# A change to a kernel

A Trainium2 kernel in Tile. Each change is traced through the code before it is run; then its result is given, and at the end why.

## The inputs

From the reference program:

~~~python
D_MODEL = 1024
BATCH = 1
SEQ = 1024
DEPTH = 1
DA_HEADS = 8
DA_HEAD_DIM = 64
DA_V_DIM = 2 * DA_HEAD_DIM
DA_QK_WIDTH = DA_HEADS * 2 * DA_HEAD_DIM
DA_V_WIDTH = DA_HEADS * DA_V_DIM
DA_Q_BLOCK = 128
SSD_D_INNER = 2 * D_MODEL
SSD_HEAD_DIM = 64
SSD_HEADS = SSD_D_INNER // SSD_HEAD_DIM
SSD_GROUPS = 4
SSD_HEADS_PER_GROUP = SSD_HEADS // SSD_GROUPS
SSD_D_STATE = 128
SSD_BC_WIDTH = SSD_GROUPS * SSD_D_STATE
SSD_XBC_WIDTH = SSD_D_INNER + 2 * SSD_BC_WIDTH
SSD_CONV = 4
SSD_CHUNK = 256
DT_MIN = 0.001
DT_MAX = 0.1
N_BRANCHES = 2
IN_SPLITS = (DA_QK_WIDTH, DA_QK_WIDTH, DA_V_WIDTH, SSD_D_INNER, SSD_XBC_WIDTH, SSD_HEADS, N_BRANCHES * D_MODEL)
IN_WIDTH = sum(IN_SPLITS)
PEER_N_KEYS = 128
PEER_N_EXPERTS = PEER_N_KEYS * PEER_N_KEYS
PEER_HEADS = 8
PEER_TOPK = 16
PEER_QUERY_DIM = 256
PEER_HALF_DIM = PEER_QUERY_DIM // 2
PEER_TOKEN_BLOCK = 512
ALPHA = (2 * DEPTH) ** 0.25
BETA = (8 * DEPTH) ** -0.25
EPS = 1e-5
~~~

The reference program's inputs, by name, type and shape:

~~~text
x: float32 [1, 1024, 1024]
c: float32 [1, 1024]
w_ada: float32 [1, 1024, 6144]
b_ada: float32 [1, 6144]
w_in: float32 [1, 1024, 10272]
conv_w: float32 [1, 4, 3072]
conv_b: float32 [1, 3072]
dt_bias: float32 [1, 32]
a_log: float32 [1, 32]
d_skip: float32 [1, 32]
ssd_norm_w: float32 [1, 2048]
lambda_q1: float32 [1, 64]
lambda_k1: float32 [1, 64]
lambda_q2: float32 [1, 64]
lambda_k2: float32 [1, 64]
da_subln_w: float32 [1, 128]
w_attn_branch: float32 [1, 1024, 1024]
w_ssd_branch: float32 [1, 2048, 1024]
w_out: float32 [1, 1024, 1024]
ln1_g: float32 [1, 1024]
ln1_b: float32 [1, 1024]
peer_w_query: float32 [1, 1024, 2048]
peer_sub_keys: float32 [1, 2, 128, 128]
peer_u: float32 [1, 16384, 1024]
peer_v: float32 [1, 16384, 1024]
ln2_g: float32 [1, 1024]
ln2_b: float32 [1, 1024]
~~~

## The kernel

This version passes the check below. Parts that the changes do not touch are left out, as marked.

~~~python
import math
from collections import deque
from contextlib import ExitStack
from itertools import chain, islice
from types import SimpleNamespace
import concourse.bass as bass
import concourse.tile as tile
from concourse import mybir
from concourse.masks import make_identity
F32 = mybir.dt.float32
F32R = mybir.dt.float32r
I32 = mybir.dt.int32
BF16 = mybir.dt.bfloat16
U32 = mybir.dt.uint32
# ... lines 15 to 17 left out
P = 128
D = 1024
T = 1024
TH = 512
KD = 8
HEADS = 8
# ... lines 24 to 29 stand in the diff
BIG = 1.0e30
ROW_LEN = [16 // (i + 1) for i in range(8)]
ROW_OFF = [sum(ROW_LEN[:i]) for i in range(8)]
def bcast_rows(ap, offset, n, parts=P):
# ... lines 34 to 50 stand in the diff
        self.ctx = ctx
    def setup(self):
        nc, tc, a, ctx = self.nc, self.tc, self.a, self.ctx
        self.dr = ctx.enter_context(tc.tile_pool(name="dr", bufs=1, space=bass.MemoryType.DRAM))
        self.ps = ctx.enter_context(tc.tile_pool(name="ps", bufs=2, space=bass.MemoryType.PSUM))
        cp, dr = self.cp, self.dr
        self.silu_c()
        self.ident = cp.tile([P, P], F32, name="ident")
        make_identity(nc, self.ident)
        self.ones = cp.tile([P, 1], F32, name="ones")
        nc.vector.memset(self.ones, 1.0)
        self.sel_last = cp.tile([P, P], F32, name="sel_last")
# ... lines 63 to 67 left out
        self.dist = cp.tile([P, T], F32, name="dist")
# ... lines 69 to 76 left out
        self.tri = cp.tile([P, 384], F32, name="tri")
        nc.vector.memset(self.tri, 1.0)
        for lo in (0, 256):
            nc.gpsimd.affine_select(
                self.tri[:, lo : lo + P], self.tri[:, lo : lo + P], pattern=[[1, P]],
                compare_op=ALU.is_ge, fill=0.0, base=0, channel_multiplier=-1,
            )
        self.iota_c = cp.tile([P, P], F32, name="iota_c")
        nc.gpsimd.iota(
# ... lines 86 to 91 stand in the diff
        self.v_d = dr.tile([HEADS, P, 4, P], F32, name="v_d")
        self.state_d = dr.tile([GROUPS, P, 512], F32, name="state_d")
        self.m_d = dr.tile([2, P, KD, TH], F32, name="m_d")
        self.b_d = dr.tile([2, P, KD, TH], F32, name="b_d")
# ... lines 96 to 101 stand in the diff
            for hb in range(2) for t in range(self.few[hb], 4)
        }
    def parameters(self):
        nc, a, cp = self.nc, self.a, self.cp
        def put(dst, src):
            i = nc.sync.dma_start(dst, src)
            self.behind(i.ins, self.after[i.ins.engine])
        def load(name, shape, src):
            t = cp.tile(shape, F32, name=name)
# ... lines 111 to 114 left out
        self.ln1 = load("ln1", [P, 2, KD], a["ln1"])
# ... lines 116 to 124 left out
        self.subln = cp.tile([P, 1], F32, name="sublns")
        nc.vector.tensor_scalar_mul(self.subln, subln, 1.0 - LAMBDA_INIT)
        self.dskip = cp.tile([P, 16], F32, name="dskip")
        ds = a["d_skip"]
        for hf in range(2):
            put(
                self.dskip[hf * 64 : hf * 64 + 64, :],
                bass.AP(tensor=ds.tensor, offset=ds.offset + hf, ap=[[0, 64], [2, 16]]),
            )
        self.neg_a = cp.tile([32, 1], F32, name="neg_a")
        nc.scalar.activation(self.neg_a, a_log, AF.Exp)
        nc.vector.tensor_scalar_mul(self.neg_a, self.neg_a, -1.0)
        lq = self.gp.tile([P, 4, 64], F32, name="lq", tag="val")
        for i in range(4):
            put(lq[:, i, :], bcast_rows(a["lambdas"], i * 64, 64))
        lp = self.gp.tile([P, 2, 64], F32, name="lp", tag="top")
        nc.vector.tensor_tensor(lp, lq[:, 0:2, :], lq[:, 2:4, :], op=ALU.mult)
        ls = cp.tile([P, 2], F32, name="ls")
        nc.vector.tensor_reduce(ls, lp, axis=AX.X, op=ALU.add)
        nc.scalar.activation(ls, ls, AF.Exp)
        self.neg_lam = cp.tile([P, 1], F32, name="neg_lam")
        nc.vector.scalar_tensor_tensor(
            self.neg_lam, ls[:, 1:2], -LAMBDA_INIT, ls[:, 0:1], op0=ALU.add, op1=ALU.subtract
        )
        self.halo = cp.tile([P, 24, 3], F32, name="halo")
        nc.vector.memset(self.halo, 0.0)
    def psum(self, name, tag=None):
        if tag is None:
            self.turn ^= 1
            tag = f"pj{self.turn}"
        return self.ps.tile([P, 512], F32, name=name, tag=tag, bufs=self.banks[tag])
    def two(self, name, shape=(P, 512), dtype=F32):
        return self.mp.tile(list(shape), dtype, name=name, tag="two", bufs=self.n_two)
    def four(self, name, shape=(P, 1024), dtype=F32):
        return self.mp.tile(list(shape), dtype, name=name, tag="four", bufs=self.n_four)
    def wsplit(self, src, kk=KD, scale=None, cols=P, after=None):
        nc, wp = self.nc, self.wp
        raw = wp.tile([P, kk, P], F32, name="wraw", tag="wraw", bufs=3)
        hi = wp.tile([P, kk, P], F32R, name="whi", tag="whi", bufs=2)
        lo = wp.tile([P, kk, P], F32R, name="wlo", tag="wlo", bufs=2)
# ... lines 165 to 167 left out
        if scale is None:
            nc.scalar.copy(hi, raw)
            i = nc.vector.tensor_tensor(lo, raw, hi.bitcast(F32), op=ALU.subtract)
        else:
            nc.scalar.activation(hi, raw, AF.Copy, scale=scale)
            i = nc.vector.scalar_tensor_tensor(
                lo, raw, scale, hi.bitcast(F32), op0=ALU.mult, op1=ALU.subtract
# ... lines 175 to 177 left out
        return hi, lo
    def rsqrt(self, x, pool, name):
        nc = self.nc
        y, t = [pool.tile(list(x.shape), F32, name=name + c, tag=name + c, bufs=2) for c in "yt"]
        nc.vector.tensor_scalar(
            y.bitcast(I32), x.bitcast(I32), -0.5, 1597463007.0, op0=ALU.mult, op1=ALU.add
        )
        for _ in range(3):
            nc.vector.tensor_tensor(t, y, y, op=ALU.mult)
            nc.vector.scalar_tensor_tensor(t, t, -0.5, x, op0=ALU.mult, op1=ALU.mult)
            nc.vector.scalar_tensor_tensor(y, t, 1.5, y, op0=ALU.add, op1=ALU.mult)
        return y
    def split(self, hi, lo, src):
        nc = self.nc
        nc.scalar.copy(hi, src)
        nc.vector.tensor_tensor(lo, src, hi.bitcast(F32), op=ALU.subtract)
    def proj(self, w, r, name, kk=KD, ps=None):
        ps = self.psum(name) if ps is None else ps
        self.projs([w], r, [ps], kk)
        return ps
    def parts(self, w, r, name):
        ps = self.psum(name)
        for k in (0, 3, 6):
            self.projs([w], r, [ps], ks=range(k, min(k + 3, KD)))
# ... lines 202 to 204 left out
    def projs(self, ws, r, pss, kk=KD, ks=None):
# ... lines 206 to 223 left out
    def turned(self, ps, src, inline=False):
        for tt in range(4):
            sl = slice(tt * P, tt * P + P)
            i = self.nc.tensor.transpose(ps[:, sl], src[:, sl], self.ident)
            if inline:
# ... lines 229 to 231 left out
    def silu_c(self):
        nc = self.nc
        self.b_col = self.cp.tile([P, 48], F32, name="b_col")
        self.acc = self.cp.tile([P, 48, 2], F32, name="mod_acc")
        self.mod = self.cp.tile([P, 48], F32, name="mod")
        c, th = self.row("c_row"), self.row("c_th")
        nc.scalar.dma_start(c, bcast_rows(self.a["c"], 0, D))
        nc.scalar.dma_start(self.b_col, self.a["b_col"])
        for lo in (8, 32):
            nc.vector.tensor_scalar_add(self.b_col[:, lo : lo + 8], self.b_col[:, lo : lo + 8], 1.0)
        nc.scalar.activation(th, c, AF.Tanh, scale=0.5)
        self.cs = []
        for i, tag in enumerate(("cand", "ci")):
            self.cs.append(self.gp.tile([P, 512], F32, name="cs", tag=tag, bufs=1))
            sl = slice(i * 512, i * 512 + 512)
            nc.vector.scalar_tensor_tensor(self.cs[i], th[:, sl], 1.0, c[:, sl], op0=ALU.add, op1=ALU.mult)
    def modulation(self, b):
        nc = self.nc
        w = self.row("wada")
# ... lines 251 to 256 left out
        nc.vector.scalar_tensor_tensor(
            self.mod[:, b : b + 1], self.acc[:, b, 0:1], self.b_col[:, b : b + 1], self.acc[:, b, 1:2],
            op0=ALU.add, op1=ALU.add,
        )
        return load
    def modulation_rest(self):
# ... lines 263 to 266 left out
        ps = self.psum("ps_mod2", tag="ms")
        nc.tensor.transpose(ps[:24, :P], self.mod[:, 24:48], self.ident)
        t = self.row("modl")[:24, :P]
        nc.vector.tensor_copy(t, ps[:24, :P])
        nc.sync.dma_start(self.mod_d, t)
        m = self.cp.tile([P, 24], F32, name="mod2")
        nc.vector.tensor_copy(m[:, 0:8], self.mod[:, 16:24])
        nc.vector.tensor_tensor(m[:, 16:24], self.ln1[:, 0, :], self.mod[:, 32:40], op=ALU.mult)
        nc.vector.tensor_tensor(m[:, 8:16], self.ln1[:, 1, :], self.mod[:, 32:40], op=ALU.mult)
        nc.vector.tensor_tensor(m[:, 8:16], m[:, 8:16], self.mod[:, 24:32], op=ALU.add)
        self.mod2 = m
    def row(self, name):
        if self.dp and name == "grow":
            return self.dp.tile([P, D], F32, name=name, tag="row2", bufs=self.n_row2)
# ... lines 281 to 288 stand in the diff
            if not hb:
                loads += [self.modulation(k), self.modulation(8 + k)]
                for i in loads:
                    if self.after:
                        self.behind(i.ins, self.after[i.ins.engine])
                    self.after = {i.ins.engine: i.ins.name}
# ... lines 295 to 297 left out
            if hb:
                nc.vector.tensor_copy(hi[:, k, :], h)
            else:
                nc.scalar.copy(hi[:, k, :], h)
            eng = nc.vector if hb else nc.gpsimd
            eng.tensor_tensor(lo[:, k, :], h, hi[:, k, :].bitcast(F32), op=ALU.subtract)
        return hi, lo
    def qkv(self, hb, h, hT, out):
        nc, a = self.nc, self.a
        q, k, v = self.two("q"), self.two("k"), self.two("v", (P, 4, P))
        if hb + h:
            nc.scalar.copy(q, (yield from self.parts(self.wsplit(a["w_in"][h]), hT, "ps_q")))
            yield 1.4
            nc.scalar.copy(k, (yield from self.parts(self.wsplit(a["w_in"][8 + h]), hT, "ps_k")))
        else:
            pss = [self.psum("ps_q"), self.psum("ps_k")]
            self.projs([self.wsplit(a["w_in"][0]), self.wsplit(a["w_in"][8])], hT, pss)
            nc.scalar.copy(q, pss[0])
            nc.scalar.copy(k, pss[1])
# ... lines 317 to 322 left out
        out.append((q, ks, vs))
        yield 1.4 if hb + h else 10.4
        vT = self.two("vT")
        nc.scalar.copy(vT, (yield from self.parts(self.wsplit(a["w_in"][16 + h]), hT, "ps_vT")))
        yield 1.4
        nc.scalar.copy(v.rearrange("p a b -> p (a b)"), self.turned(self.psum("ps_v", tag="ms"), vT))
# ... lines 329 to 332 left out
    def head(self, hb, h, big, qkv):
        hd = SimpleNamespace(hb=hb, big=big)
# ... lines 335 to 339 left out
        hd.ms = self.mp.tile([P, 4], F32, name="att_m", tag="att_m", bufs=2)
        return hd
    def att_scores(self, u, j):
# ... lines 343 to 345 left out
        if j == 0:
            u.e, u.st = [], self.mp.tile([P, 10], F32, name="att_s", tag="att_s", bufs=6)
# ... lines 348 to 350 left out
        for c0 in range(0, n, 512):
            w = min(512, n - c0)
            sc = self.psum("ps_s", tag="S")
# ... lines 354 to 356 left out
            at = 8 + j if c0 + w < n else j
            nc.vector.tensor_tensor_reduce(
                e[:, c0 : c0 + w], sc[:, :w], hd.bias[:, off + c0 : off + c0 + w], scale=-0.125,
                scalar=low, op0=ALU.add, op1=ALU.min, accum_out=st[:, at : at + 1],
            )
            low = st[:, at : at + 1]
# ... lines 363 to 366 left out
        u.e.append(e)
        if j:
# ... lines 369 to 372 left out
            nc.vector.scalar_tensor_tensor(
                u.e[0][:, :n], e[:, :n], st[:, 6:7], u.e[0][:, :n], op0=ALU.mult, op1=ALU.add
            )
    def att_turn(self, u):
        nc = self.nc
        u.aT = self.four("aT", (P, 8, P))
        for k0 in range(0, u.nk, 4):
            kn = min(4, u.nk - k0)
            ps = self.psum("ps_aT", tag="ms")
            for kt in range(kn):
                nc.tensor.transpose(
                    ps[:, kt * P : kt * P + P], u.e[0][:, (k0 + kt) * P : (k0 + kt + 1) * P], self.ident
                )
            nc.scalar.copy(u.aT[:, k0 : k0 + kn, :].rearrange("p a b -> p (a b)"), ps[:, : kn * P])
    def att_values(self, u):
        nc, hd = self.nc, u.hd
        av = self.psum("ps_av", tag="ms")
# ... lines 390 to 393 left out
        sq = self.mp.tile([P, P], F32, name="att_q", tag="att_q", bufs=2)
# ... lines 395 to 398 left out
    def att_norm(self, hd):
        nc, ms, on = self.nc, hd.ms, hd.on
        nc.vector.tensor_scalar(ms, ms, 1.0 / P, EPS, op0=ALU.mult, op1=ALU.add)
        rs = self.rsqrt(ms, self.mp, "att")
        nc.vector.tensor_tensor(on, on, rs.unsqueeze(2).to_broadcast([P, 4, P]), op=ALU.mult)
    def att_out(self, hd):
        ps = self.psum("ps_oT", tag="ms")
        for qt in range(4):
            self.nc.tensor.transpose(ps[:, qt * P : qt * P + P], hd.on[:, qt, :], self.ident)
        self.split(*hd.big, ps)
    def attention(self, hb, hT, heads, big, start):
# ... lines 410 to 414 left out
        for i in range(4 * HEADS + 1):
            h, qt = divmod(i, 4)
            u = None
            if h < HEADS:
                if qt == 0:
                    while len(heads) <= h:
                        yield from more()
                    hd = self.head(hb, h, big[h], heads[h])
# ... lines 423 to 426 left out
            if qt != 0:
                yield from more()
# ... lines 429 to 434 left out
            if qt != 2:
                yield from more()
# ... lines 437 to 444 left out
            yield from more(99 if qt == 0 else 1)
# ... lines 446 to 451 left out
    def bigs(self, n):
        return [
            [self.bp.tile([P, TH], F32R, name=x, tag=x, bufs=b) for x, b in (("bighi", 8), ("biglo", 9))]
            for _ in range(n)
        ]
    def held(self, tag):
        return self.bp.tile([P, TH], F32, name="held", tag=tag, bufs=8 if tag == "bighi" else 9)
    def join(self, big):
        return _Cat(big, 0), _Cat(big, 1)
    def attn_out(self, hb, hT, big):
        nc, a = self.nc, self.a
        for oc in range(KD):
            th = self.gate_of(64 + oc, hT)
            ps = self.proj(self.wsplit(a["w_attn"][oc], scale=self.subln), self.join(big), "ps_b")
            nc.vector.scalar_tensor_tensor(th, th, 1.0, ps, op0=ALU.add, op1=ALU.mult)
# ... lines 467 to 469 left out
        ps = self.proj(self.wsplit(self.a["w_in"][blk]), hT, "ps_g")
        th = self.two("th")
        self.nc.scalar.activation(th, ps, AF.Tanh, scale=0.5)
        return th
    def ssd_dt(self, hb, hT):
        nc, a = self.nc, self.a
        ps = yield from self.parts(self.wsplit(a["w_dt"], cols=32), hT, "ps_dt")
# ... lines 477 to 499 left out
    def ssd_decays(self, hb, x, cum):
        nc, mp = self.nc, self.mp
        ps = self.psum("ps_dtT", tag="ms")
# ... lines 503 to 512 left out
        ps = self.psum("ps_end", tag="ms")
# ... lines 514 to 536 left out
        ps = yield from self.parts(self.wsplit(a["w_in"][40 + blk]), hT, "ps_x")
# ... lines 538 to 570 left out
        ps = self.psum("ps_bt", tag="ms")
# ... lines 572 to 640 left out
    def ssd_pair(self, heads):
        yp = self.psum("ps_y", tag="S")
        for half, mm in enumerate(heads):
            for i, (o, n, l, r) in enumerate(mm):
                self.nc.tensor.matmul(
                    yp[half * 64 : half * 64 + 64, o : o + n], l, r, start=i == 0, stop=i == len(mm) - 1,
                    skip_group_check=True,
                )
        return yp
    def gate_z(self, blk, hT, th):
        nc = self.nc
        ps = self.proj(self.wsplit(self.a["w_in"][24 + blk]), hT, "ps_z")
        nc.scalar.activation(th, ps, AF.Tanh, scale=0.5)
        nc.vector.scalar_tensor_tensor(th, th, 1.0, ps, op0=ALU.add, op1=ALU.mult)
    def ssd_gate(self, blk, xT, yp, y, zz):
        nc = self.nc
        nc.vector.scalar_tensor_tensor(
            y, xT, self.dskip[:, blk : blk + 1], yp, op0=ALU.mult, op1=ALU.add
# ... lines 659 to 661 left out
    def ssd_squares(self, yq, ssq, pr):
        nc = self.nc
        ps = self.psum("ps_sq", tag="ms")
# ... lines 665 to 669 left out
    def ssd(self, hb, hT, dts, bc, xT):
        big = []
        for g in range(GROUPS):
            zz, ys = [self.held("bighi")], []
# ... lines 674 to 678 left out
            ssq = self.mp.tile([P, 4, 4], F32, name="ssq", tag="ssq", bufs=2)
            nbc, nxT = [], []
            for pr in range(4):
                if pr < 3:
                    zz.append(self.held("bighi"))
# ... lines 684 to 690 left out
                ys.append(self.held("biglo"))
                self.ssd_gate(4 * g + pr, xT[pr], yp, ys[pr], zz[pr])
                yield 4.0
                if g + 1 < GROUPS:
                    for b in ((17 + g,), (21 + g,), (0, 1), (2,))[pr]:
                        if pr < 2:
                            nbc.append((yield from self.conv(hb, b, hT)))
                        else:
                            nxT.append((yield from self.conv(hb, 4 * g + 4 + b, hT)))
                        yield 1.4
            self.ssd_squares(zz[3], ssq, 3)
            big += self.ssd_norm(g, ys, ssq)
            if g + 1 < GROUPS:
                nxT.append((yield from self.conv(hb, 4 * g + 7, hT)))
                yield 1.4
            bc, xT = nbc, nxT
            if g % 2:
                yield from self.ssd_out(hb, g // 2, hT, big)
                big = []
    def ssd_norm(self, g, ys, ssq):
        nc, mp = self.nc, self.mp
        r = mp.tile([P, 4], F32, name="ssd_r", tag="ssd_r", bufs=2)
        nc.vector.tensor_reduce(r, ssq, axis=AX.X, op=ALU.add)
        nc.vector.tensor_scalar(r, r, 1.0 / 512, EPS, op0=ALU.mult, op1=ALU.add)
        r = self.rsqrt(r, mp, "ssd_")
        rb = self.psum("ps_rb", tag="ms")
        for tt in range(4):
            nc.tensor.matmul(
                rb[:, tt * P : tt * P + P], r[:, tt : tt + 1].to_broadcast([P, P]), self.ident, start=True, stop=True
            )
        big = []
        for b, y in enumerate(ys):
# ... lines 723 to 725 left out
            big += self.bigs(1)
            self.split(*big[-1], y)
        return big
    def ssd_out(self, hb, rnd, hT, big):
# ... lines 730 to 732 left out
        for oc in range(KD):
            if rnd:
                if oc + 2 < KD:
                    gates.append(self.gate_of(74 + oc, hT))
# ... lines 737 to 741 left out
            ps = self.proj(self.wsplit(a["w_ssd"][rnd][oc]), self.join(big), "ps_b")
            if rnd:
                nc.vector.tensor_tensor(first, first, ps, op=ALU.add)
                nc.vector.scalar_tensor_tensor(th, th, 1.0, first, op0=ALU.add, op1=ALU.mult)
                nc.vector.tensor_tensor(m, m, th, op=ALU.add)
                ms.append(m)
            else:
                first = self.two("first")
                nc.scalar.copy(first, ps)
# ... lines 751 to 754 left out
    def merged(self):
        nc = self.nc
        big = self.bigs(KD)
        for (hi, lo), m in zip(big, self.ms):
            nc.scalar.activation(hi, m, AF.Copy, scale=0.5)
            nc.vector.scalar_tensor_tensor(lo, m, 0.5, hi.bitcast(F32), op0=ALU.mult, op1=ALU.subtract)
        return big
    def moments(self, vs, pool, name, nb=2):
        nc, n = self.nc, len(vs)
        ag = pool.tile([P, n, 2], F32, name=name + "g", tag=name + "g", bufs=2)
        for i, v in enumerate(vs):
            bn = pool.tile([P, nb, 6], F32, name=name + "s", tag=name + "s", bufs=max(n, 2))
            for c in range(nb):
                nc.vector.bn_stats(bn[:, c, :], v[:, c * D // nb : (c + 1) * D // nb])
# ... lines 769 to 772 left out
    def post_norm(self, hb, mg, fill):
        nc, a, mp = self.nc, self.a, self.mp
        v = [self.four("v") for _ in range(4)]
        for tt in range(4):
            t0 = hb * TH + tt * P
            nc.sync.dma_start(v[tt], a["x"][t0 : t0 + P, :])
        o = []
        for oc in range(KD + 1):
            new = {0: (0, 1), 1: (), KD: ()}.get(oc, (oc,))
            ps = [self.psum("ps_o") for _ in new]
            self.projs([self.wsplit(a["w_out"][n]) for n in new], self.join(mg), ps)
            for n, x in zip(new, ps):
                o.append(self.two("o"))
                nc.scalar.activation(o[n], x, AF.Copy, scale=self.mod2[:, n : n + 1])
            if oc == KD:
                yield from islice(fill, 1)
            if oc:
                ps = self.turned(self.psum("ps_ot", tag="ms"), o[oc - 1], inline=True)
                for tt in range(4):
                    vc = v[tt][:, (oc - 1) * P : oc * P]
                    nc.vector.scalar_tensor_tensor(
                        vc, vc, ALPHA, ps[:, tt * P : tt * P + P], op0=ALU.mult, op1=ALU.add
                    )
            yield 5.2
        big = self.bigs(KD)
        mean, rs = self.moments(v, mp, "ln1", 4)
        off = mp.tile([P, 4], F32, name="ln1o", tag="ln1o", bufs=2)
# ... lines 800 to 810 left out
        yield from islice(fill, 5)
        for b in range(KD):
            ps = self.psum("ps_hT", tag="ms")
            for tt in range(4):
                i = nc.tensor.transpose(ps[:, tt * P : tt * P + P], v[tt][:, b * P : b * P + P], self.ident)
# ... lines 816 to 819 left out
            if b % 2:
                nc.vector.tensor_scalar(h, ps, scale, shift, op0=ALU.mult, op1=ALU.add)
            else:
                nc.scalar.activation(h, ps, AF.Identity, scale=scale, bias=shift)
            self.split(*big[b], h)
            yield 1.0
            if b in (2, 4, 6):
                yield from islice(fill, 1)
        yield from fill
        rows = []
        for src, off in ((a["ln1_g"], 0), (a["ln1_b"], 0), (self.mod_d, D), (self.mod_d, 0)):
            rows.append(self.row("lnr"))
            nc.sync.dma_start(rows[-1], bcast_rows(src, off, D))
        self.late = v, rows
# ... lines 834 to 840 stand in the diff
                    nc.gpsimd.dma_start(self.h2s_d[part][:, k, :], big[k][part][:, g0:])
    def rows_out(self, hb):
        nc = self.nc
        v, rows = self.late
        for tt in range(4):
            sl = slice(hb * TH + tt * P, hb * TH + tt * P + P)
            nc.vector.tensor_tensor(v[tt], v[tt], rows[0], op=ALU.mult)
            nc.vector.tensor_tensor(v[tt], v[tt], rows[1], op=ALU.add)
            nc.sync.dma_start(self.x1_d[sl, :], v[tt])
            if tt < self.few[hb]:
                h2 = self.row("h2")
                nc.vector.tensor_tensor(h2, v[tt], rows[2], op=ALU.mult)
                nc.vector.tensor_tensor(h2, h2, rows[3], op=ALU.add)
                nc.sync.dma_start(self.h2_d[sl, :], h2)
            yield
    def first_half(self):
# ... lines 857 to 865 stand in the diff
        nc.vector.max(val[:, 0:8], src)
        nc.vector.max_index(idx[:, 0:8], val[:, 0:8], src)
        nc.vector.match_replace(work, val[:, 0:8], src, -3.0e38)
        nc.vector.max(val[:, 8:16], work)
        nc.vector.max_index(idx[:, 8:16], val[:, 8:16], work)
    def scores(self, hb, hT):
        nc, a = self.nc, self.a
        rows = self.rows_out(hb)
        q, copies = [], [None, None]
        for hj in range(17):
            if hj >= 2:
                next(rows, None)
            new = {0: (0, 1), 1: (), 16: ()}.get(hj, (hj,))
            ps = [self.psum("ps_pq") for _ in new]
            self.projs([self.wsplit(a["w_query"][n], after=copies[-2]) for n in new], hT, ps)
            for x in ps:
                q.append(self.two("pq"))
                copies.append(nc.vector.tensor_copy(q[-1], x).ins.name)
            if hj:
                ps = self.psum("ps_sc", tag="ms")
# ... lines 886 to 893 left out
                i = nc.vector.tensor_copy(s.rearrange("p a b -> p (a b)"), ps)
                self.behind(i.ins, copies[-1])
                nc.scalar.dma_start(
                    self.sc_d[hb * 4 : hb * 4 + 4, :, hj - 1, :].rearrange("t p k -> p t k"), s
                )
            yield 6.0
    def route(self, tile_no):
        nc, gp = self.nc, self.gp
        small = lambda name, dt=F32, b=1: gp.tile([P, 8, 2, 16], dt, name=name, tag=name, bufs=b)
        val, idx, fi = small("val"), small("idx", U32), small("fi")
        for half in range(2):
            s = self.row("scr").rearrange("p (a b) -> p a b", a=8)
            nc.sync.dma_start(s, self.sc_d[tile_no, :, half * 8 : half * 8 + 8, :])
            for i in range(8):
                hj = half * 8 + i
                w = gp.tile([P, P], F32, name="tkw", tag="tkw", bufs=2)
                self.top16(val[:, hj // 2, hj % 2, :], idx[:, hj // 2, hj % 2, :], s[:, i, :], w)
                if i % 2:
                    yield 2.0
        flat = "p a b c -> p (a b c)"
        nc.vector.tensor_copy(fi.rearrange(flat), idx.rearrange(flat))
        nc.vector.tensor_scalar_mul(fi[:, :, 0, :], fi[:, :, 0, :], 128.0)
        cand, ci = [
            gp.tile([P, 512], F32, name=x, tag=x, bufs=1)[:, : 8 * NCAND].rearrange("p (a b) -> p a b", a=8)
            for x in ("cand", "ci")
        ]
        for dst, s in ((cand, val), (ci, fi)):
            for i in range(8):
                n = ROW_LEN[i]
                nc.vector.tensor_tensor(
                    dst[:, :, ROW_OFF[i] : ROW_OFF[i] + n], s[:, :, 1, 0:n],
                    s[:, :, 0, i : i + 1].to_broadcast([P, 8, n]), op=ALU.add,
                )
            nc.vector.tensor_tensor(
                dst[:, :, 42:50], s[:, :, 0, 8:16], s[:, :, 1, 0:1].to_broadcast([P, 8, 8]), op=ALU.add
            )
        yield 2.0
        top = gp.tile([P, 8, 16], F32, name="top", tag="top", bufs=1)
        pos = gp.tile([P, 8, 16], U32, name="pos", tag="pos", bufs=1)
        for h in range(8):
            w = gp.tile([P, P], F32, name="tkw", tag="tkw", bufs=2)
            self.top16(top[:, h, :], pos[:, h, :], cand[:, h, :], w[:, :NCAND])
        yield 4.0
        fpos = gp.tile([P, 8, 16], F32, name="fpos", tag="fpos", bufs=1)
        nc.vector.tensor_copy(fpos.rearrange("p a b -> p (a b)"), pos.rearrange("p a b -> p (a b)"))
        fe = gp.tile([P, 8, 16], F32, name="fe", tag="fe", bufs=1)
        for h in range(8):
            oh = self.row("oh")[:, : 16 * NCAND].rearrange("p (a b) -> p a b", a=16)
            nc.vector.tensor_tensor(
                oh, fpos[:, h, :].unsqueeze(2).to_broadcast([P, 16, NCAND]),
                self.iota_c[:, :NCAND].unsqueeze(1).to_broadcast([P, 16, NCAND]), op=ALU.is_equal,
            )
            nc.vector.tensor_tensor(
                oh, oh, ci[:, h, :].unsqueeze(1).to_broadcast([P, 16, NCAND]), op=ALU.mult
            )
            nc.vector.tensor_reduce(fe[:, h, :], oh, axis=AX.X, op=ALU.add)
            yield 2.5
        g = gp.tile([P, 8, 16], F32, name="g", tag="g", bufs=3)
        nc.vector.tensor_tensor(g, top, top[:, :, 0:1].to_broadcast([P, 8, 16]), op=ALU.subtract)
        nc.scalar.activation(g, g, AF.Exp)
        sm = gp.tile([P, 8], F32, name="gsum", tag="gsum", bufs=1)
        nc.vector.tensor_reduce(sm, g, axis=AX.X, op=ALU.add)
        nc.vector.reciprocal(sm, sm)
        nc.vector.tensor_tensor(g, g, sm.unsqueeze(2).to_broadcast([P, 8, 16]), op=ALU.mult)
# ... lines 958 to 968 stand in the diff
                u, u, 1.0, h2, op0=ALU.mult, op1=ALU.mult, accum_out=act[:, k : k + 1]
            )
# ... lines 971 to 985 stand in the diff
            out=r, out_offset=None, in_=table,
            in_offset=bass.IndirectOffsetOnAxis(ap=ei[:, k : k + 1], axis=0),
        )
        return r
    def finish(self, t0, y, src=None):
        nc, a = self.nc, self.a
        x1, rows = self.row("gx1"), []
        nc.sync.dma_start(x1, self.x1_d[t0 : t0 + P, :])
        for r, off in ((self.mod_d, 2 * D), (a["ln2_g"], 0), (a["ln2_b"], 0)):
            rows.append(self.row("gr2"))
            nc.sync.dma_start(rows[-1], bcast_rows(r, off, D))
        if src is None:
            nc.vector.tensor_tensor(y, y, rows[0], op=ALU.mult)
        else:
            for c, ps in enumerate(src):
                cs = slice(c * 512, c * 512 + 512)
                nc.vector.tensor_tensor(y[:, cs], ps, rows[0][:, cs], op=ALU.mult)
        nc.vector.scalar_tensor_tensor(y, x1, ALPHA, y, op0=ALU.mult, op1=ALU.add)
        mean, rs = self.moments([y], self.gp, "ln2")
        nc.vector.scalar_tensor_tensor(y, y, mean, rows[1], op0=ALU.subtract, op1=ALU.mult)
        nc.vector.scalar_tensor_tensor(y, y, rs, rows[2], op0=ALU.mult, op1=ALU.add)
# ... lines 1007 to 1019 stand in the diff
    def spread(self, t, fe, g):
        nc, gp = self.nc, self.gp
        keys = self.row("keys")[:, : 2 * P].rearrange("p (a b) -> p a b", a=2)
# ... lines 1023 to 1033 stand in the diff
            if k < P:
                first, second = [gp.tile([P, P], F32, name=x, tag=x, bufs=self.behind_by + 1) for x in ("first_k", "second_k")]
                nc.vector.tensor_scalar(
                    first, self.iota_c, at[:, 0, k : k + 1], at[:, 2, k : k + 1], op0=ALU.is_equal, op1=ALU.mult
                )
                nc.vector.tensor_scalar(second, self.iota_c, at[:, 1, k : k + 1], None, op0=ALU.is_equal)
                ready.append((first, second))
# ... lines 1041 to 1063 stand in the diff
        ]
        prev = None
        for e in range(P + 1):
            if e < P:
                ps = self.psum("ps_u", tag="pj0")
                self.proj(self.wsplit(a["peer_uT"][e]), r, "ps_u", ps=ps[:, :n])
                if e % 8 == 0:
                    gt = dp.tile([P, len(tiles) * 16, 8, 8], F32, name="gl", tag="gl", bufs=2)
                    for i, t in enumerate(tiles):
                        nc.sync.dma_start(gt[:, i * 16 : i * 16 + 16], self.g_d[t][:, :, e : e + 8, :])
                t = dp.tile([P, n], F32, name="act_t", tag="act_t", bufs=3)
                nc.scalar.activation(t, ps[:, :n], AF.Gelu)
                tv = t.rearrange("p (i t) -> p i t", t=8)
                nc.vector.tensor_tensor(tv, tv, gt[:, :, e % 8, :], op=ALU.mult)
                w = [dp.tile([P, n], F32R, name=x, tag=x, bufs=2) for x in ("ehi", "elo")]
                self.split(w[0], w[1], t)
                yield n / 512 * 5.2
            if prev:
                v = self.wsplit(a["peer_v"][(e - 1) * P : e * P, :].rearrange("p (k c) -> p k c", k=KD))
                for tt in range(len(tiles)):
                    for x, y in ((0, 0), (0, 1), (1, 0)):
                        for c in range(2):
                            nc.tensor.matmul(
                                acc[2 * tt + c], prev[x][:, tt * P : tt * P + P],
                                v[y].rearrange("p k c -> p (k c)")[:, c * 512 : c * 512 + 512],
                                start=e == 1 and x + y == 0, stop=e == P and x == 1,
                            )
                yield n / 512 * 5.2
            prev = w
        for i, t in enumerate(tiles):
            self.finish(t * P, self.row("dy"), src=acc[2 * i : 2 * i + 2])
            yield 1.0
    def main(self):
        hT = self.hidden(0)
        self.parameters()
        self.side.append(self.modulation_rest())
        yield 10.0
        heads = []
        for hb in range(2):
            if not hb:
                yield from self.qkv(hb, 0, hT, heads)
            big, start = self.bigs(KD), []
            yield from self.attention(hb, hT, heads, big, start)
            dts, *bc = start
            xT = []
            for b in range(4):
                xT.append((yield from self.conv(hb, b, hT)))
# ... lines 1111 to 1113 left out
            yield from self.attn_out(hb, hT, big)
            yield from self.ssd(hb, hT, dts, bc, xT)
            if hb == 0:
                while self.mod2 is None:
                    self.step()
            heads, fill = [], iter(())
            big = self.merged()
            if hb == 0:
                hT = self.hidden(1)
# ... lines 1123 to 1129 stand in the diff
                self.plan(0)
    def step(self):
        insts = self.nc.cur_bb.bb.instructions
        n = len(insts)
        cost = 0.0
        if self.urgent:
            x = next(self.urgent, None)
            if x is None:
                self.urgent = None
            else:
                cost = x
        if self.side:
            x = next(self.side[0], None)
            if x is None:
                self.side.popleft()
            else:
                cost += x
        for i in insts[n:]:
            if self.after.get(i.engine):
                self.behind(i, self.after[i.engine])
            if i.engine == mybir.EngineType.Pool:
                if self.pool:
                    self.behind(i, self.pool)
                self.pool = i.name
        return max(cost, 0.6)
    def drive(self, gen, ratio, lag):
        credit, last = 0.0, deque()
        while True:
            insts = self.nc.cur_bb.bb.instructions
            n = len(insts)
            with self.tc.high_priority(offset=self.ahead):
                cost = next(gen, None)
            if cost is None:
                self.after = {}
                return
            last.append({i.engine: i.name for i in insts[n:] if i.engine in PACED})
            if len(last) > lag:
                self.after.update(last.popleft())
            credit += cost * ratio
            while credit > 0 and (self.side or self.urgent):
                credit -= self.step()
            if not self.side and not self.urgent:
                credit = 0.0
    def plan(self, hb):
        while self.urgent:
            self.step()
        self.urgent = self.routing(hb)
    def run(self):
        tc = self.tc
        self.cp = self.ctx.enter_context(tc.tile_pool(name="cp", bufs=1))
        self.side = deque()
# ... lines 1181 to 1203 stand in the diff
        self.t = [p[i][:, first:] for p in pairs]
    def __getitem__(self, key):
        s, k, c = key
        return self.t[k][s, c]
def layout(i):
    import numpy as np
# ... lines 1210 to 1216 left out
    o = {
# ... lines 1218 to 1220 left out
        "w_adaT": g["w_ada"].T.reshape(48, P, D),
        "b_col": g["b_ada"].reshape(48, P).T,
        "w_in": blocks(main),
        "w_dt": w_in[:, 8192:8224].reshape(KD, P, 32).transpose(1, 0, 2),
# ... lines 1225 to 1235 left out
        "ln1": np.stack([g["ln1_g"].reshape(KD, P).T, g["ln1_b"].reshape(KD, P).T], axis=1),
# ... lines 1237 to 1241 left out
        "peer_uT": g["peer_u"].reshape(P, P, KD, P).transpose(0, 3, 2, 1),
        "peer_v": g["peer_v"],
# ... lines 1244 to 1247 left out
def kernel(**inputs):
    import concourse.bacc as _bacc
    from concourse.bass_utils import run_bass_kernel_spmd as _run
# ... lines 1251 to 1255 left out
    out = nc.dram_tensor("out_0", (T, D), F32, kind="ExternalOutput").ap()
# ... lines 1257 to 1259 left out
    return r.results[0]["out_0"].reshape(1, T, D)
~~~

## The check

Each version is built for the chip and then run in the instruction-level simulator with its race detector on. The run must end, and the outputs must be finite and agree with the reference within bounds. A version can fail by a data race, a semaphore race, a deadlock, NaN or inf, wrong values, a read of memory that it has not written, or a refusal by the build. The simulator fills memory that was never written with NaN and refuses most reads of bytes that still belong to an earlier tile. Tile gives a tile its slot at its first write; tiles of one tag take their slots in the order in which the code first writes them, while other ready work may be reordered; a deadlock over slots is found when the kernel is built.

## Change 1, to the kernel above

~~~diff
--- before.py
+++ after.py
@@ -24,6 +24,7 @@
 GROUPS = 4
 NSEL = 128
 NCAND = 50
+OWN = 8
 ALPHA = 2.0 ** 0.25
 EPS = 1e-5
 LAMBDA_INIT = 0.8 - 0.6 * math.exp(0.0)
@@ -34,17 +35,17 @@
     return bass.AP(tensor=ap.tensor, offset=ap.offset + offset, ap=[[0, parts], [1, n]])
 PACED = mybir.EngineType.DVE, mybir.EngineType.SP
 class Block:
-    n_two = 13
+    n_two = 12
     n_four = 5
-    n_row = 7
-    n_row2 = 5
+    n_row = 6
+    n_row2 = 9
     ahead = 1000000
     ratio = 0.55
     ratio1 = 0.5
-    ratio2 = 0.35
     lag = 6, 2
-    behind_by = 4
-    few = 1, 1
+    behind_by = 2
+    rows_by = 4
+    few = 2, 3
     banks = {"pj0": 1, "pj1": 1, "ms": 2, "S": 3, "gate": 1}
     def __init__(self, ctx, tc, a, out):
         self.tc, self.nc, self.a, self.out = tc, tc.nc, a, out
@@ -86,6 +87,10 @@
             self.iota_c, pattern=[[1, P]], base=0, channel_multiplier=0,
             allow_small_or_imprecise_dtypes=True,
         )
+        self.own = []
+        for i in range(2):
+            self.own.append(cp.tile([P, OWN * 2 * OWN], F32, name=f"own{i}"))
+            nc.gpsimd.memset(self.own[i], 0.0)
         self.mod_d = dr.tile([24, P], F32, name="mod_d")
         self.cum_d = dr.tile([2, 32, TH], F32, name="cum_d")
         self.kT_d = dr.tile([HEADS, P, TH], F32, name="kT_d")
@@ -96,6 +101,7 @@
         self.x1_d = dr.tile([T, D], F32, name="x1_d")
         self.h2_d = dr.tile([T, D], F32, name="h2_d")
         self.sc_d = dr.tile([8, P, 16, P], F32, name="sc_d")
+        self.y_d = dr.tile([8, P, D], F32, name="y_d")
         self.h2s_d = [dr.tile([P, KD, TH - P * self.few[0]], F32R, name=f"h2s_d{i}") for i in range(2)]
         self.g_d = {
             hb * 4 + t: dr.tile([P, 16, P, 8], F32, name=f"g_d{hb * 4 + t}")
@@ -281,8 +287,8 @@
         return self.gp.tile([P, D], F32, name=name, tag="row", bufs=self.n_row)
     def hidden(self, hb):
         nc, a = self.nc, self.a
-        hi = self.bp.tile([P, KD, TH], F32R, name="hhi", tag="hhi")
-        lo = self.bp.tile([P, KD, TH], F32R, name="hlo", tag="hlo")
+        hi = self.hp.tile([P, KD, TH], F32R, name="hhi", tag="hhi")
+        lo = self.hp.tile([P, KD, TH], F32R, name="hlo", tag="hlo")
         for k in range(KD):
             x, h = self.two("xT"), self.two("hT")
             loads = [nc.sync.dma_start(x, a["xT"][k * P : k * P + P, hb * TH : hb * TH + TH])]
@@ -834,7 +840,9 @@
         self.h2T = self.join(big)
         g0 = P * self.few[hb]
         if hb:
-            self.h2x = _Cat(big, 0, g0), _Cat(big, 1, g0)
+            for part in range(2):
+                for k in range(KD):
+                    nc.gpsimd.dma_start(self.h2x[part][:, k, TH - P * self.few[0] :], big[k][part][:, g0:])
         else:
             for k in range(KD):
                 for part in range(2):
@@ -857,9 +865,9 @@
         n = TH - P * self.few[0]
         r = []
         for part, nm in enumerate(("hhi", "hlo")):
-            t = self.bp.tile([P, KD, TH], F32R, name=nm, tag=nm)
+            t = self.hp.tile([P, KD, TH], F32R, name=nm, tag=nm)
             self.nc.gpsimd.dma_start(t[:, :, :n], self.h2s_d[part])
-            r.append(t[:, :, :n])
+            r.append(t[:, :, : n + TH - P * self.few[1]])
         return r
     def top16(self, val, idx, src, work):
         nc = self.nc
@@ -958,11 +966,11 @@
         self.routed = fe.rearrange("p a b -> p (a b)"), g.rearrange("p a b -> p (a b)")
     def gathered(self, tile_no):
         nc, a, gp = self.nc, self.a, self.gp
-        ei, g = self.picked[tile_no]
+        ei, ej, g = self.picked[tile_no]
         t0 = tile_no * P
         h2 = self.row("gh2")
         nc.sync.dma_start(h2, self.h2_d[t0 : t0 + P, :])
-        act = gp.tile([P, NSEL], F32, name="act", tag="act", bufs=2)
+        act = gp.tile([P, NSEL], F32, name="act", tag="act", bufs=1)
         for k in range(NSEL):
             u = self.gather(a["peer_u"], ei, k)
             nc.vector.scalar_tensor_tensor(
@@ -971,15 +979,52 @@
             yield 1.2
         nc.scalar.activation(act, act, AF.Gelu)
         nc.vector.tensor_tensor(act, act, g, op=ALU.mult)
+        yield from self.claim()
+        ps = self.psum("ps_wT", tag="gate")
+        self.inline(nc.tensor.transpose, ps[:, :P], act, self.ident)
+        wt = gp.tile([P, P], F32, name="wt", tag="wt", bufs=1)
+        nc.scalar.copy(wt, ps[:, :P])
+        self.claimed = False
+        n = 2 * OWN
+        rows = deque()
+        for k in range(P + self.rows_by):
+            if k < P:
+                b, r, half = k // n, k % n // 2, k % 2
+                rows.append(self.gather(a["peer_v"], ej, b * n + half * OWN + r))
+            if k >= self.rows_by and k % 2:
+                j = k - self.rows_by
+                b, r = j // n, j % n // 2
+                own = self.own[b % 2]
+                if r == 0:
+                    nc.vector.tensor_copy(
+                        bass.AP(tensor=own.tensor, offset=own.offset, ap=[own.ap[0], [2 * OWN + 1, OWN], [OWN, 2]]),
+                        wt[:, b * n : b * n + n].rearrange("p (h r) -> p r h", h=2),
+                    )
+                    yield from self.claim()
+                    ps = self.psum("ps_y", tag="gate")
+                left = own.rearrange("p (r h c) -> p r h c", r=OWN, h=2)
+                for half in range(2):
+                    v = rows.popleft()
+                    for c in range(2):
+                        at = 32 * (2 * c + half)
+                        self.inline(
+                            nc.tensor.matmul, ps[at : at + OWN, :], left[:, r, half], v[:, c * 512 : c * 512 + 512],
+                            start=r == 0, stop=r == OWN - 1, skip_group_check=True,
+                        )
+                if r == OWN - 1:
+                    ys = gp.tile([P, 512], F32, name="ys", tag="ys", bufs=1)
+                    nc.scalar.copy(ys, ps)
+                    self.claimed = False
+                    for half in range(2):
+                        for c in range(2):
+                            at = 32 * (2 * c + half)
+                            t = b * n + half * OWN
+                            nc.scalar.dma_start(self.y_d[tile_no, t : t + OWN, c * 512 : c * 512 + 512], ys[at : at + OWN, :])
+            yield 1.2
         y = self.row("gy")
-        for k in range(NSEL):
-            v = self.gather(a["peer_v"], ei, k)
-            if k == 0:
-                nc.vector.tensor_scalar(y, v, act[:, k : k + 1], None, op0=ALU.mult)
-            else:
-                nc.vector.scalar_tensor_tensor(y, v, act[:, k : k + 1], y, op0=ALU.mult, op1=ALU.add)
-            yield 1.2
+        nc.sync.dma_start(y, self.y_d[tile_no])
         self.finish(t0, y)
+        del self.picked[tile_no]
     def gather(self, table, ei, k):
         r = self.row("grow")
         self.nc.gpsimd.indirect_dma_start(
@@ -1007,13 +1052,21 @@
         nc.sync.dma_start(self.out[t0 : t0 + P, :], y)
     def routing(self, hb):
         nc, gp = self.nc, self.gp
-        for t in range(4 * hb, 4 * hb + 4):
+        tiles = range(4 * hb, 4 * hb + 4)
+        for t in reversed(tiles) if hb else tiles:
+            while len(self.picked) == 3:
+                yield 0.0
             yield from self.route(t)
             fe, g = self.routed
             if t < 4 * hb + self.few[hb]:
-                ei = gp.tile([P, NSEL], I32, name="ei", tag="ei", bufs=2)
+                ei, ej = [gp.tile([P, NSEL], I32, name=x, tag=x, bufs=3) for x in ("ei", "ej")]
                 nc.vector.tensor_copy(ei, fe)
-                self.picked[t] = ei, g
+                yield from self.claim()
+                ps = self.psum("ps_ej", tag="gate")
+                self.inline(nc.tensor.transpose, ps[:, :P], fe, self.ident)
+                nc.vector.tensor_copy(ej, ps[:, :P])
+                self.claimed = False
+                self.picked[t] = ei, ej, g
                 self.side.append(self.gathered(t))
             else:
                 yield from self.spread(t, fe, g)
@@ -1023,11 +1076,13 @@
         nc.vector.tensor_scalar(keys[:, 0], fe, 1.0 / 128, -127.0 / 256, op0=ALU.mult, op1=ALU.add)
         nc.vector.tensor_scalar(keys[:, 0], keys[:, 0], 12582912.0, 12582912.0, op0=ALU.add, op1=ALU.subtract)
         nc.vector.scalar_tensor_tensor(keys[:, 1], keys[:, 0], -128.0, fe, op0=ALU.mult, op1=ALU.add)
+        yield from self.claim()
         ps = self.psum("ps_key", tag="gate")
         for i, x in enumerate((keys[:, 0], keys[:, 1], g)):
             self.inline(nc.tensor.transpose, ps[:, i * P : i * P + P], x, self.ident)
         at = gp.tile([P, 3, P], F32, name="at", tag="at", bufs=1)
         nc.scalar.copy(at.rearrange("p a b -> p (a b)"), ps[:, : 3 * P])
+        self.claimed = False
         yield 2.0
         ready = deque()
         for k in range(P + self.behind_by):
@@ -1041,23 +1096,29 @@
             if k >= self.behind_by:
                 n = k - self.behind_by
                 if n % 4 == 0:
+                    yield from self.claim()
                     ps = self.psum("ps_gate", tag="gate")
                 first, second = ready.popleft()
                 self.inline(nc.tensor.matmul, ps[:, n % 4 * P : n % 4 * P + P], second, first, start=True, stop=True)
                 if n % 8 == 0:
-                    gs = self.row("gs").rearrange("p (i t) -> p t i", t=8)
+                    gs = gp.tile([P, D], F32, name="gs", tag="gs", bufs=1).rearrange("p (i t) -> p t i", t=8)
                 if n % 4 == 3:
                     nc.scalar.copy(gs[:, n % 8 - 3 : n % 8 + 1, :], ps.rearrange("p (t i) -> p t i", t=4))
+                    self.claimed = False
                 if n % 8 == 7:
                     nc.scalar.dma_start(self.g_d[t][:, n // 8], gs.rearrange("p t i -> p i t"))
             if k % 2:
                 yield 1.0
+    def claim(self):
+        while self.claimed:
+            yield 0.0
+        self.claimed = True
     def inline(self, op, *args, **kw):
         with self.tc.high_priority(offset=self.ahead):
             return op(*args, **kw)
-    def dense(self, hb, r):
+    def dense(self, r):
         nc, a, dp = self.nc, self.a, self.dp
-        tiles = range(hb * 4 + self.few[hb], hb * 4 + 4)
+        tiles = list(self.g_d)
         n = P * len(tiles)
         acc = [
             self.psum("ps_v", tag=t) for t in ("S", "S", "S", "ms", "ms", "pj1")[: 2 * len(tiles)]
@@ -1123,7 +1184,7 @@
                 fill = chain(*[self.qkv(1, h, hT, heads) for h in range(2)])
                 yield 10.0
             else:
-                self.h1x = self.first_half()
+                self.h2x = self.first_half()
             yield from self.post_norm(hb, big, fill)
             yield from self.scores(hb, self.h2T)
             if hb == 0:
@@ -1181,23 +1242,21 @@
         self.after, self.last, self.pool = {}, None, None
         self.mod2, self.picked = None, {}
         self.turn, self.dp, self.urgent = 0, None, None
+        self.claimed = False
         with ExitStack() as c:
             self.gp = c.enter_context(tc.tile_pool(name="gp", bufs=1))
             with tc.high_priority(offset=self.ahead):
                 self.setup()
-            self.bp = c.enter_context(tc.tile_pool(name="bp", bufs=1))
+            self.hp = c.enter_context(tc.tile_pool(name="hp", bufs=1))
             self.wp = c.enter_context(tc.tile_pool(name="wp", bufs=1))
-            with tc.tile_pool(name="mp", bufs=1) as self.mp:
+            with tc.tile_pool(name="bp", bufs=1) as self.bp, tc.tile_pool(name="mp", bufs=1) as self.mp:
                 self.drive(self.main(), self.ratio, self.lag[0])
                 while self.urgent:
                     self.step()
             with tc.tile_pool(name="dp", bufs=1) as self.dp:
                 self.plan(1)
-                self.drive(self.dense(0, self.h1x), self.ratio1, self.lag[1])
-                while self.urgent:
-                    self.step()
-                self.drive(self.dense(1, self.h2x), self.ratio2, self.lag[1])
-                while self.side:
+                self.drive(self.dense(self.h2x), self.ratio1, self.lag[1])
+                while self.side or self.urgent:
                     self.step()
 class _Cat:
     def __init__(self, pairs, i, first=0):
~~~

### Trace

1. Inventory, in diff order.
   - Constants: `OWN = 8`; `n_two` 13 to 12, `n_row` 7 to 6, `n_row2` 5 to 9, `few` (1,1) to (2,3), `behind_by` 4 to 2, `rows_by = 4`.
   - `setup`: `own0`/`own1` of [128,128], zeroed; DRAM `y_d` of [8,128,1024].
   - `hidden` and `first_half`: tags `hhi`/`hlo` move to pool `hp`; the returned width is n + TH − P·few[1].
   - `post_norm`: hb 1 copies `big` by DMA into `h2x`.
   - `gathered`: transpose of `act`, gathers through `ej`, matmuls into `ps_y` (tag `gate`), copy to `ys`, DMAs to `y_d`, read back as `gy`.
   - `routing`: reversed order for hb 1, limit of three picked, `ej` by PE transpose.
   - `spread`: `claim`/`claimed` around the one `gate` bank; `gs` gets its own tag.
   - `dense`: one pass over `list(self.g_d)`.
   - `main`/`run`: `h2x` from `first_half`, `bp` closed before `dp`, one `drive` of `dense`.

2. The `own` layout. "p (r h c)" gives column 16r + 8h + c, so the diagonal c = r is 17r + 8h. The access pattern steps [17, 8] and [8, 2] from 0, which is exactly that. The last element is 119 + 8 = 127, inside the row. The source "p (h r) -> p r h" reads `wt` column 8h + r of the block. The rest stays 0 from `memset`. The layout is right.

3. Gather order. For k = 0, 1, 2 the tokens are b·16 + 0, 8, 1. Consumption starts at k = 5 (j = 1, r = 0) and pops tokens 0 and 8. At k = 67, j = 63: b = 3, r = 7, popping 55 and 63. At k = 131, j = 127: b = 7, r = 7, popping 119 and 127. 64 trips pop 128 rows. The deque peaks at 6. `ej[k, t]` is fe transposed, so column t fetches the 128 experts of token t. The arithmetic agrees with sum over k of act[t,k]·V.

4. Can the six gathered rows wedge the `row` tag, now of 6 slots, beside four live `lnr` rows? The matmul on the first gathered row needs only that row, `own` and the bank, so it can run and release before the third row gets its slot. Readers of `rows[0]` and `rows[1]` need no later `row` tile. No cycle appears in the printed lines.

5. Matmul placement and groups. `at = 32 * (2 * c + half)` gives 0, 32, 64, 96, each output [8, 512], one bank wide. `start=r == 0` clears bits per quadrant. The Trainium skill's PSUM page puts the zero region at bank × written quadrants, so the four groups do not disturb each other. Accumulation over r = 0..7 is sound: column r is nonzero only in trip r.

6. What does the evacuation read? The lines are `ps = self.psum("ps_y", tag="gate")`, matmuls into `ps[at : at + OWN, :]`, then `nc.scalar.copy(ys, ps)`. The copy reads all 128 partitions × 512 columns. Written are partitions 0-7, 32-39, 64-71 and 96-103, which is 32 of 128. Partitions 8-31, 40-63, 72-95 and 104-127 are never written under the tile `ps_y`. No memset covers them.

7. Do the unwritten partitions hold something that belongs to this tile? `banks["gate"]` is 1, so this bank was last `ps_wT`, `ps_ej`, `ps_key`, `ps_gate` or an earlier `ps_y`. `ps_wT` wrote all 128 partitions in columns 0-127 right before the first `ps_y` (other `gate` users may come between). The bytes in partitions 8-31 therefore belong to an earlier tile, or were never written. The PSUM page says a matmul leaves data on inactive partitions of its quadrant untouched, so nothing fills them. The later DMAs take only `ys[at : at + OWN, :]`, so the values would do no harm on a chip, but the copy itself reads them and the check refuses such a read. `modulation_rest` by contrast copies only `ps[:24, :P]`. This is met on the first block of the first gathered tile, on every schedule.

8. `claim`. One holder, others yield 0.0; `step` advances both `urgent` and `side[0]`, and returns at least 0.6. The claim in `spread` at n%4 == 0 is closed at n%4 == 3, the one for `ps_y` in `gathered` at r == 7, and those for `ps_key`, for `ps_wT` and in `routing` at once. The holder always progresses. The limit of three in `picked` frees through `del self.picked[tile_no]`, run by the side queue. No livelock.

9. Widths. few = (2,3): `h2s_d` is 256 wide, `first_half` returns 256 + 128 = 384. The hb 1 DMA targets columns 256: (128) from `big[...][:, 384:]` (128). `list(self.g_d)` is [2, 3, 7], matching the column order. `acc` uses six banks: three S, two ms, pj1. `ps_u` uses pj0 and the side uses gate. Eight in all, consistent.

10. Is `g_d[7]` written before `dense` reads it? `self.plan(1)` only sets `self.urgent = self.routing(1)`, a generator not yet advanced. `drive` calls `next(gen)` first. In that first trip, e = 0 satisfies `e % 8 == 0` and issues `nc.sync.dma_start(gt[...], self.g_d[t][:, :, e : e + 8, :])` for t = 7. `spread(7)` is emitted only by later `step()` calls. The removed lines `while self.urgent: self.step()` between the two dense passes were what placed the hb 1 writes before their reads. Reversed tile order does not help: no part of tile 7 is routed by e = 0. Tracking follows program order, so the read has no writer to wait for and takes never-written DRAM.

11. `y_d`: eight blocks of 16 tokens, both halves and both column halves, fill all of [128,1024] before `gy` reads it, ordered by Tile. The SBUF total cannot be formed from the printed lines.

12. Weighing. Two faults of the same kind stand: the full-bank `nc.scalar.copy(ys, ps)` over 96 unwritten partitions, and the `g_d[7]` load ahead of its writes. Both are certain on every schedule. The first comes earlier in the run. The stale partitions never reach the output, so a refused read is the expected form; the second could otherwise appear as NaN. The forecast is a read of bytes not written by their tile.

Verdict before the run: it reads memory that it has not written, or goes out of bounds (chance of passing: 4 in 100).

### Result

The version read memory that it had not written, or went out of bounds.

~~~text
RuntimeError: Attempt to read data for psum tensor ps_y_17142 (id: 851) accessed memory that's potentially conflicting with
  - ps_gate_17118 (line 161, 
~~~

## Trying a fix

Steps 6 and 7 found it: `ps_y_17142` is read where `ps_gate_17118`, the bank's earlier tile, still owns bytes (message cut at line 161). The copy must keep to the four written strips. Step 10's early read of `g_d[7]` is mended too, by finishing `spread` first.

~~~diff
--- before.py
+++ after.py
@@ -1014,5 +1014,6 @@
                 if r == OWN - 1:
                     ys = gp.tile([P, 512], F32, name="ys", tag="ys", bufs=1)
-                    nc.scalar.copy(ys, ps)
+                    for at in range(0, P, 32):
+                        nc.scalar.copy(ys[at : at + OWN, :], ps[at : at + OWN, :])
                     self.claimed = False
                     for half in range(2):
@@ -1071,4 +1072,5 @@
             else:
                 yield from self.spread(t, fe, g)
+                self.spread_done.add(t)
     def spread(self, t, fe, g):
         nc, gp = self.nc, self.gp
@@ -1243,4 +1245,5 @@
         self.mod2, self.picked = None, {}
         self.turn, self.dp, self.urgent = 0, None, None
+        self.spread_done = set()
         self.claimed = False
         with ExitStack() as c:
@@ -1256,4 +1259,6 @@
             with tc.tile_pool(name="dp", bufs=1) as self.dp:
                 self.plan(1)
+                while len(self.spread_done) < len(self.g_d):
+                    self.step()
                 self.drive(self.dense(self.h2x), self.ratio1, self.lag[1])
                 while self.side or self.urgent:
~~~

Each strip copy reads only the eight partitions its matmuls wrote, and the DMAs take the same strips. The new loop ends because tile 7 is routed first with at most two tiles picked, so all of `g_d[7]` is written in program order before `dense` loads it. No buffer is added. What remains is a hidden slot cycle in the six `row` slots, or a fault in the parts that the refused read kept from running. Chance of passing: 77 in 100.

The patched version passed the check.

The pass confirms that no refused read is left, and that the slots and the SBUF total hold for this version; the patched version was not run on a chip. The patch cures the fault. The `g_d[7]` hunk was not tested alone. It issues four copies per block in place of one, and emits no `dense` code until tile 7 is spread; waiting just before the `gt` load would leave the e = 0 projection ahead of those steps.

## Why change 1 failed

The deciding rule for the evacuation is the check's: most reads, this copy among them, may touch only bytes written under their own tile. The Trainium skill's PSUM page adds that a matmul leaves the data on inactive partitions of its quadrant untouched, so nothing fills the gaps. Before the change `gathered` used no PSUM at all, and the `gate` users shown here read only columns that 128-partition outputs had filled.

For `g_d[7]` the rule is that a load waits only for writes that stand before it in program order. The removed `while self.urgent: self.step()` between the two dense passes gave that order.

For the first read only the checker objects: the DMAs out take `ys[at : at + OWN, :]`, so stale rows never leave `ys`. The separate early load of `g_d[7]` would feed unwritten DRAM into `dense` on a chip; not run.

The trace in hindsight. The forecast was right. Steps 6 and 7 decided it. Step 7 listed `ps_gate` among the possible former holders, and the message picks it. Whether the first block was the one that failed is not shown.

Step 10's second fault was not reached by the failing run. By the code it is real: `drive` runs `next(gen, None)` before any `step()`, so the e = 0 load precedes `spread(7)`. The patched version does not have it: it steps until `spread_done` holds as many tiles as `g_d`, before `dense` is driven.

Step 4 (no slot cycle) and step 11 (no SBUF total) rested partly on left-out lines or left the matter open; the pass of the patched version, which adds no buffer, shows that neither the slots nor the space is at fault in it.

To carry over. When small matmul outputs are placed at quadrant starts of a reused PSUM bank, compare the partitions written with those the evacuation reads. When two passes over generated work are merged, check that every DRAM tile's writes are still emitted before its first load.
